# A change to a kernel

A Trainium2 kernel in Tile. Each change is traced through the code before it is run; then its result is given, and at the end why.

## The inputs

From the reference program:

~~~python
D_MODEL = 1024
BATCH = 1
SEQ = 256
DEPTH = 2
HEAD_DIM = 64
NA_HEADS = 8
NA_WIDTH = NA_HEADS * HEAD_DIM
GRID_W = 64
NA_KH_MAX = 8
NA_KW = 16
NA_QCOLS = 16
NA_KCOLS = NA_QCOLS + NA_KW
SW_HEADS = 8
SW_KV_HEADS = 2
SW_GROUP = SW_HEADS // SW_KV_HEADS
SW_WIDTH = SW_HEADS * HEAD_DIM
SW_KV_WIDTH = SW_KV_HEADS * HEAD_DIM
SW_WINDOW = 128
SW_BLOCK = 128
ROT_DIM = HEAD_DIM // 4
ROPE_THETA = 500000.0
OFF_QNA = NA_WIDTH
OFF_KNA = 2 * NA_WIDTH
OFF_VNA = 3 * NA_WIDTH
OFF_QSW = OFF_VNA + SW_WIDTH
OFF_KSW = OFF_QSW + SW_KV_WIDTH
OFF_VSW = OFF_KSW + SW_KV_WIDTH
N_BRANCHES = 2
PROJ_COLS = OFF_VSW + N_BRANCHES * D_MODEL
D_FF_DENSE = 2816
N_EXPERTS = 8
TOP_K = 2
D_FF_EXPERT = 3584
N_DENSE_LAYERS = (DEPTH + 1) // 2
N_MOE_LAYERS = DEPTH // 2
DEEPNORM_ALPHA = (2 * DEPTH) ** 0.25
DEEPNORM_BETA = (8 * DEPTH) ** -0.25
LN_EPS = 1e-5
NEG_INF = -1e30
kernel_name = "hybrid_natten_swa_moe_deepnorm"
~~~

The reference program's inputs, by name, type and shape:

~~~text
x: float32 [1, 256, 1024]
emb_ln_g: float32 [1024]
emb_ln_b: float32 [1024]
w_in: float32 [2, 1024, 4352]
b_gate: float32 [2, 2048]
na_rpb: float32 [2, 8, 15, 31]
sw_sink: float32 [2, 8]
w_branch_na: float32 [2, 512, 1024]
w_branch_sw: float32 [2, 512, 1024]
w_out: float32 [2, 1024, 1024]
ln1_g: float32 [2, 1024]
ln1_b: float32 [2, 1024]
ffn_w_gate: float32 [1, 1024, 2816]
ffn_w_up: float32 [1, 1024, 2816]
ffn_w_down: float32 [1, 2816, 1024]
moe_router: float32 [1, 1024, 8]
moe_w_gate: float32 [1, 8, 1024, 3584]
moe_w_up: float32 [1, 8, 1024, 3584]
moe_w_down: float32 [1, 8, 3584, 1024]
ln2_g: float32 [2, 1024]
ln2_b: float32 [2, 1024]
~~~

## The kernel

This version passes the check below.

~~~python
import math
from contextlib import ExitStack
import numpy as np
import concourse.bass as bass
import concourse.tile as tile
from concourse import mybir
from concourse.bass import ds
from concourse._compat import with_exitstack
F32 = mybir.dt.float32
F32R = mybir.dt.float32r
BF16 = mybir.dt.bfloat16
I32 = mybir.dt.int32
AF = mybir.ActivationFunctionType
OP = mybir.AluOpType
AX = mybir.AxisListType
S, D, DEPTH = 256, 1024, 2
KC = D // 128
HD = 64
NH = 8
GRID_W, NA_KW = 64, 16
PROJ = 4352
FD, FE, NE = 2816, 3584, 8
ALPHA = (2 * DEPTH) ** 0.25
EPS = 1e-5
NEG = -1e30
RPB_R, RPB_C = 15, 31
EARLY, LAST, BIAS = 8, 3, 1
SLOTS = 128
C_COS, C_SIN, C_SWM, C_NAM, C_TRI, C_IOTA, C_J, C_LOW, C_ID, C_END = np.cumsum(
    [0, 16, 16, 512, 64, 128, 128, 128, 64, 128]).tolist()
def make_consts():
    c = np.zeros((128, C_END), np.float32)
    inv = np.float32(1.0) / (np.float32(500000.0) ** (np.arange(0, 16, 2, dtype=np.float32) / np.float32(16)))
    ang = np.arange(S, dtype=np.float32)[:, None] * inv[None, :].astype(np.float32)
    c[:, C_COS:C_SIN] = np.cos(ang).reshape(2, 128, 8).transpose(1, 0, 2).reshape(128, 16)
    c[:, C_SIN:C_SWM] = np.sin(ang).reshape(2, 128, 8).transpose(1, 0, 2).reshape(128, 16)
    q = np.arange(S)[:, None]
    k = np.arange(S)[None, :]
    m = np.where(np.abs(q - k) <= 128, 0.0, NEG).astype(np.float32)
    c[:, C_SWM:C_NAM] = m.reshape(2, 128, S).transpose(1, 0, 2).reshape(128, 512)
    qc = GRID_W - 1 - np.arange(128)[:, None] % GRID_W
    kc = np.arange(GRID_W)[None, :]
    st = np.clip(qc - NA_KW // 2, 0, GRID_W - NA_KW)
    c[:, C_NAM:C_TRI] = np.where((kc >= st) & (kc < st + NA_KW), 0.0, NEG)
    p = np.arange(128)
    c[:, C_TRI:C_IOTA] = (p[:, None] < p[None, :])
    c[:, C_IOTA:C_J] = p[None, :] + 1
    c[:, C_ID:C_END] = np.eye(128)
    c[p, C_J + p + 63 - 2 * (p % 64)] = 1.0
    c[:, C_LOW:C_ID] = (np.arange(8)[None, :] < np.arange(8)[:, None]).reshape(1, 64)
    return c
@with_exitstack
def tile_encoder(ctx: ExitStack, tc: tile.TileContext, x_in, emb_g, emb_b, w_in, b_gate, na_rpb, sw_sink,
                 w_bna, w_bsw, w_out, ln1_g, ln1_b, ffn_g, ffn_u, ffn_d, router, moe_g, moe_u, moe_d,
                 ln2_g, ln2_b, pcol_in, consts_in, out):
    nc = tc.nc
    pe, act, dve, pool = nc.tensor, nc.scalar, nc.vector, nc.gpsimd
    cp = ctx.enter_context(tc.tile_pool(name="consts", bufs=1))
    wp = ctx.enter_context(tc.tile_pool(name="weights", bufs=4))
    xp = ctx.enter_context(tc.tile_pool(name="xres", bufs=1))
    bp = ctx.enter_context(tc.tile_pool(name="branches", bufs=1))
    rp = ctx.enter_context(tc.tile_pool(name="route", bufs=1))
    sp = ctx.enter_context(tc.tile_pool(name="small", bufs=4))
    pp = ctx.enter_context(tc.tile_pool(name="psum", bufs=4, space=bass.MemoryType.PSUM))
    def mm_bank():
        return pp.tile([128, 512], F32, tag="mm", name="mm")
    def acc_bank(i):
        return pp.tile([128, 512], F32, tag=f"a{i}", name=f"a{i}", bufs=1)
    flip = [0]
    def tr_bank():
        flip[0] ^= 1
        return acc_bank(2 + flip[0])
    def y_bank():
        flip[0] ^= 1
        return acc_bank(flip[0])
    xt = xp.tile([128, 2, D], F32, name="x")
    xsrc = x_in[0].rearrange("(t p) d -> p t d", p=128)
    for n in range(2):
        nc.sync.dma_start(xt[:, 0, n * 512:(n + 1) * 512], xsrc[:, 0, n * 512:(n + 1) * 512])
    pcol = cp.tile([128, 96], F32, name="pcol")
    ident = cp.tile([128, 128], F32, name="ident")
    nc.sync.dma_start(ident, consts_in[:, C_ID:C_END])
    nc.sync.dma_start(pcol, pcol_in)
    nc.sync.dma_start(xt[:, 1], xsrc[:, 1])
    cst = cp.tile([128, C_ID], F32, name="cst")
    rev = cst[:, C_J:C_LOW]
    tri = cst[:, C_TRI:C_IOTA]
    iota = cst[:, C_IOTA:C_J]
    low = cst[:, C_LOW:C_ID].rearrange("p (e f) -> p e f", e=NE)
    cos = cst[:, C_COS:C_SIN].rearrange("p (t f) -> p t f", t=2)
    sin = cst[:, C_SIN:C_SWM].rearrange("p (t f) -> p t f", t=2)
    swm = cst[:, C_SWM:C_NAM].rearrange("p (t k) -> p t k", t=2)
    nam = cst[:, C_NAM:C_TRI]
    sinks = cp.tile([128, DEPTH, NH], F32, name="sinks")
    revr = cp.tile([128, 128], F32R, name="revr")
    def late_loads():
        nc.sync.dma_start(cst, consts_in[:, :C_ID])
        nc.sync.dma_start(sinks, sw_sink.rearrange("l h -> (l h)").partition_broadcast(128))
        dve.tensor_copy(revr, rev)
    eps = cp.tile([128, 1], F32, name="eps")
    dve.memset(eps, EPS)
    hold = []
    def hold_back(n, a, v):
        hold[:] = [n, a.ins, v.ins]
    splitters = []
    extra = []
    turn = [0]
    only_extra = [None]
    def raw_tile(room=None):
        turn[0] += 1
        if room or (room is None and len(extra) > 1 and turn[0] % 8 < 4):
            return extra[0].tile([128, 2048], F32, tag="xraw", name="xraw")
        return wp.tile([128, 2048], F32, tag="raw", name="raw")
    def load_w(src, a, b):
        raw = raw_tile(only_extra[0])[:, :a * b].rearrange("p (a b) -> p a b", a=a)
        nc.sync.dma_start(raw, src)
        hi = wp.tile([128, 2048], F32R, tag="hi", name="hi")[:, :a * b].rearrange("p (a b) -> p a b", a=a)
        lo = wp.tile([128, 2048], F32R, tag="lo", name="lo")[:, :a * b].rearrange("p (a b) -> p a b", a=a)
        behind, after = hold and hold[0] <= 0, hold[1:]
        if hold:
            hold[0] -= 1
            if hold[0] < -8:
                hold.clear()
        with ExitStack() as es:
            if behind:
                es.enter_context(tc.issue_after(after[0]))
            act.activation(hi, raw, AF.Copy)
        with ExitStack() as es:
            if behind:
                es.enter_context(tc.issue_after(after[1]))
            (splitters.pop() if splitters else dve).tensor_sub(lo, raw, hi)
        return hi, lo
    def mm3(o, lh, ll, rh, rl, first, last):
        pe.matmul(o, lh, rh, start=first, stop=False)
        pe.matmul(o, lh, rl, start=False, stop=False)
        pe.matmul(o, ll, rh, start=False, stop=last)
    sq = []
    def ln_stats(v):
        st = sp.tile([128, 2, 6], F32, name="bnst")
        mv = sp.tile([128, 2], F32, name="bnmv")
        rs = sp.tile([128, 1], F32, name="bnrs")
        for i in range(2):
            dve.bn_stats(st[:, i], v[:, i * 512:(i + 1) * 512])
        dve.bn_aggr(mv, st)
        sq[:] = [act.activation(rs, mv[:, 1:2], AF.Sqrt, bias=eps)]
        dve.reciprocal(rs, rs)
        return mv[:, 0:1], rs
    def ln_norm(v):
        mean, rs = ln_stats(v)
        return sq[0], dve.tensor_scalar(v, v, mean, rs, op0=OP.subtract, op1=OP.mult)
    def bcast(v, eng=pool):
        g = xp.tile([128, D], F32, tag="gb", name="gb", bufs=1)
        eng.dma_start(g, v.partition_broadcast(128))
        return g
    def ln_apply(x, g, bsrc, eng):
        for t in range(2):
            eng.tensor_mul(x[:, t], x[:, t], g)
        b = bcast(bsrc)
        for t in range(2):
            last = eng.tensor_add(x[:, t], x[:, t], b)
        return last
    def ln_col(ln, c):
        return pcol[:, ln * 16 + c:ln * 16 + c + 1], pcol[:, ln * 16 + 8 + c:ln * 16 + 9 + c]
    def new_xT():
        return (xp.tile([128, KC, S], F32R, tag="xTh", name="xTh"),
                xp.tile([128, KC, S], F32R, tag="xTl", name="xTl"))
    def to_xT(x, ln, t, hi, lo, full=None, share=False):
        tk = slice(t * 128, (t + 1) * 128)
        for c4 in range(2):
            cs = slice(4 * c4, 4 * c4 + 4)
            ps = mm_bank().rearrange("p (c s) -> p c s", c=4)
            for i in range(4):
                c = 4 * c4 + i
                pe.transpose(ps[:, i], x[:, t, c * 128:(c + 1) * 128], ident)
            if full is not None:
                f = full[:, cs, tk]
            else:
                f = sp.tile([128, 4, 128], F32, tag="xTf", name="xTf", bufs=2)
            for i in range(4):
                g, b = ln_col(ln, 4 * c4 + i)
                if (full is not None or share) and i % 2:
                    dve.tensor_scalar(f[:, i], ps[:, i], g, b, op0=OP.mult, op1=OP.add)
                else:
                    act.activation(f[:, i], ps[:, i], AF.Identity, bias=b, scale=g)
            if full is None:
                dve.tensor_copy(hi[:, cs, tk], f)
                dve.tensor_sub(lo[:, cs, tk], f, hi[:, cs, tk])
    def finish(x, accs, t):
        for n in range(2):
            sl = x[:, t, n * 512:(n + 1) * 512]
            dve.scalar_tensor_tensor(sl, sl, ALPHA, accs[2 * t + n], op0=OP.mult, op1=OP.add)
        a, v = ln_norm(x[:, t])
        if t:
            hold_back(3, a, v)
    def mixer(l, xh, xl, rest, x, mp, close_attention, early):
        ap = open_pool("att%d" % l, 1, "right")
        win = w_in[l].rearrange("(c p) n -> p c n", p=128)
        def load_cols(c0, n):
            return [load_w(win[:, kh * 4:kh * 4 + 4, c0:c0 + n], 4, n) for kh in range(2)]
        def proj_x(ws, n, t, evict):
            ps = mm_bank()[:, :n]
            tk = slice(t * 128, (t + 1) * 128)
            for c in range(KC):
                wh, wl = ws[c // 4]
                mm3(ps, xh[:, c, tk], xl[:, c, tk], wh[:, c % 4], wl[:, c % 4], c == 0, c == 7)
            evict(t, ps)
        def proj_w(c0, evict):
            wh, wl = load_w(win[:, :, c0:c0 + 256], 8, 256)
            ps = mm_bank().rearrange("p (m s) -> p m s", m=2)
            for m in range(2):
                for c in range(KC):
                    cs = slice(m * 128, (m + 1) * 128)
                    mm3(ps[:, m], wh[:, c, cs], wl[:, c, cs], xh[:, c], xl[:, c], c == 0, c == 7)
            evict(ps)
        qksw = ap.tile([128, 2, 10, HD], F32, tag="qksw", name="qksw")
        vsw = ap.tile([128, 2, 2, HD], F32, name="vsw")
        vna = ap.tile([128, 2, NH, HD], F32, name="vna")
        qkT = ap.tile([128, 2, 4, S], F32, tag="qkT", name="qkT")
        qsT = ap.tile([128, 4, S], F32, name="qsT")
        ksT = ap.tile([128, 2, S], F32, name="ksT")
        gates = [mp.tile([128, 2, S], F32, tag="gm", name="gate", bufs=8) for _ in range(8)]
        def ev_kv(t, ps):
            act.activation(qksw[:, t, 8:10].rearrange("p h d -> p (h d)"), ps[:, :128], AF.Copy)
            act.activation(vsw[:, t].rearrange("p h d -> p (h d)"), ps[:, 128:256], AF.Copy)
        def ev_q(t, ps):
            act.activation(qksw[:, t, 0:8].rearrange("p h d -> p (h d)"), ps, AF.Copy, scale=0.125)
        def ev_vna(t, ps):
            act.activation(vna[:, t].rearrange("p h d -> p (h d)"), ps, AF.Copy)
        if l == 0:
            splitters[:] = [dve, pool]
        wkv, wq = load_cols(2048, 256), load_cols(1536, 512)
        if l == 0:
            late_loads()
        for t in range(2):
            if t:
                last = rest()
            proj_x(wkv, 256, t, ev_kv)
            proj_x(wq, 512, t, ev_q)
        wv = load_cols(1024, 512)
        for t in range(2):
            proj_x(wv, 512, t, ev_vna)
        x1, x2 = qksw[:, :, :, 0:8], qksw[:, :, :, 8:16]
        cb = cos[:, :, None, :].to_broadcast([128, 2, 10, 8])
        sb = sin[:, :, None, :].to_broadcast([128, 2, 10, 8])
        rope = ap.tile([128, 3, 2, 10, 8], F32, tag="pt", name="rope", bufs=2)
        ra, rb, rc = (rope[:, i] for i in range(3))
        dve.tensor_mul(ra, x1, cb)
        dve.tensor_mul(rb, x2, sb)
        dve.tensor_mul(rc, x1, sb)
        dve.tensor_sub(x1, ra, rb)
        dve.tensor_mul(ra, x2, cb)
        dve.tensor_add(x2, ra, rc)
        kdup = ap.tile([128, 2, 2, 2, HD], F32, tag="pt", name="kdup", bufs=2)
        for i in range(2):
            dve.tensor_copy(kdup[:, :, :, i], qksw[:, :, 8:10])
        for c2 in range(3):
            ps = tr_bank().rearrange("p (c s) -> p c s", c=2)
            for i in range(2):
                for t in range(2):
                    ts = slice(t * 128, (t + 1) * 128)
                    src = qksw[:, t, 4 * c2 + 2 * i:4 * c2 + 2 * i + 2] if c2 < 2 else kdup[:, t, i]
                    pe.transpose(ps[:, i, ts], src.rearrange("p h d -> p (h d)"), ident)
            act.activation(qsT[:, 2 * c2:2 * c2 + 2] if c2 < 2 else ksT, ps, AF.Copy)
        def scores(c, qT, kT, sc, add, sink):
            nm = sp.tile([128, 4], F32, name="nm")
            src = []
            if add is None:
                nbh = ap.tile([128, 2, 2, S], F32R, tag="qksw", name="nbh")
            pss = [mm_bank().rearrange("p (t s) -> p t s", t=2) for _ in range(2)]
            if add is None:
                for i in range(2):
                    nbl = sp.tile([128, 2, S], F32R, tag="xTf", name="nbl", bufs=2)
                    act.activation(nbh[:, i], sc[:, i], AF.Copy)
                    dve.tensor_sub(nbl, sc[:, i], nbh[:, i])
                    pe.matmul(pss[i], revr, nbh[:, i], start=True, stop=False)
                    pe.matmul(pss[i], revr, nbl, start=False, stop=False)
            for qt in range(2):
                for i in range(2):
                    pr = slice(i * 64, (i + 1) * 64)
                    pe.matmul(pss[i][:, qt], qT[pr, qt * 128:(qt + 1) * 128], kT[pr], start=add is not None,
                              stop=add is not None or qt == 1)
            for i in range(2):
                ps = pss[i]
                if add is None:
                    dve.reduce_max(nm[:, 2 * i:2 * i + 2], ps, axis=AX.X)
                    src += [ps[:, 0], ps[:, 1]]
                else:
                    dve.tensor_add(sc[:, i], ps, add)
            sc4 = sc.rearrange("p i t s -> p (i t) s")
            den = sp.tile([128, 4], F32, name="den")
            rec = sp.tile([128, 4], F32, name="rec")
            if add is not None:
                src = [sc4[:, j] for j in range(4)]
                dve.reduce_max(nm, sc4, axis=AX.X)
            if sink is not None:
                sk = sink.to_broadcast([128, 2, 2])
                dve.tensor_tensor(nm.rearrange("p (i t) -> p i t", i=2), nm.rearrange("p (i t) -> p i t", i=2), sk,
                                  op=OP.max)
            dve.tensor_scalar(nm, nm, -1.0, None, op0=OP.mult)
            for j in range(4):
                act.activation(sc4[:, j], src[j], AF.Exp, bias=nm[:, j:j + 1], accum_out=den[:, j:j + 1])
            if sink is not None:
                es = sp.tile([128, 4], F32, name="es")
                dve.tensor_tensor(es.rearrange("p (i t) -> p i t", i=2), nm.rearrange("p (i t) -> p i t", i=2), sk,
                                  op=OP.add)
                act.activation(es, es, AF.Exp)
                dve.tensor_add(den, den, es)
            dve.reciprocal(rec, den)
            dve.tensor_mul(sc4, sc4, rec[:, :, None].to_broadcast([128, 4, S]))
        def attend(sc, v, yh, yl):
            pts = []
            for i in range(2):
                ps = tr_bank().rearrange("p (k s) -> p k s", k=2)
                for kc in range(2):
                    for qt in range(2):
                        pe.transpose(ps[:, kc, qt * 128:(qt + 1) * 128], sc[:, i, qt, kc * 128:(kc + 1) * 128], ident)
                pt = ap.tile([128, 2, S], F32, tag="pt", name="pt", bufs=2)
                act.activation(pt, ps, AF.Copy)
                pts.append(pt)
            def out():
                yb = y_bank()[:, :S]
                for kc in range(2):
                    for i in range(2):
                        pe.matmul(yb[i * 64:(i + 1) * 64], v(kc, i), pts[i][:, kc], start=kc == 0, stop=kc == 1)
                act.activation(yh, yb, AF.Copy)
                dve.tensor_sub(yl, yb, yh)
            return out
        sw = bp.tile([128, 2, 4, S], F32R, tag="br0", name="sw")
        na = bp.tile([128, 2, 4, S], F32R, tag="br1", name="na")
        swh, swl, nah, nal = sw[:, 0], sw[:, 1], na[:, 0], na[:, 1]
        def sw_scores(c):
            sc = ap.tile([128, 2, 2, S], F32, tag="sc", name="sc", bufs=3)
            scores(c, qsT[:, c], ksT[:, c // 2], sc, swm, sinks[:, l, 2 * c:2 * c + 2, None])
            return lambda: attend(sc, lambda kc, i: vsw[:, kc, c // 2], swh[:, c], swl[:, c])
        def na_bias(c):
            sc = ap.tile([128, 2, 2, S], F32, tag="sc", name="nb", bufs=3)
            for qt in range(2):
                for r in range(2):
                    for i in range(2):
                        off = ((l * NH + 2 * c + i) * RPB_R + 7 - 2 * qt - r) * RPB_C + 15 - 63
                        src = bass.AP(tensor=na_rpb.tensor, offset=na_rpb.offset + off,
                                      ap=[[1, 64], [RPB_C, 4], [1, 64]])
                        pool.dma_start(sc[r * 64:(r + 1) * 64, i, qt].rearrange("p (k c) -> p k c", k=4), src)
            v = sc.rearrange("p i t (k c) -> p (i t k) c", k=4)
            pool.tensor_add(v, v, nam[:, None, :].to_broadcast([128, 16, 64]))
            return sc
        def na_scores(c, sc):
            scores(c, qkT[:, 0, c], qkT[:, 1, c], sc, None, None)
            return lambda: attend(sc, lambda kc, i: vna[:, kc, 2 * c + i], nah[:, c], nal[:, c])
        def ev_qk(c):
            return lambda ps: act.activation(qkT[:, c // 2, 2 * (c % 2):2 * (c % 2) + 2], ps, AF.Copy,
                                             scale=0.125 if c < 2 else 1.0)
        def ev_gate(j):
            def ev(ps):
                for m in range(2):
                    b, g = divmod(2 * j + m, 8)
                    act.activation(gates[g][:, b], ps[:, m], AF.Identity,
                                   bias=pcol[:, 64 + l * 16 + 2 * j + m:65 + l * 16 + 2 * j + m])
            return ev
        turned, out, nbs = None, None, {}
        for u in range(12):
            proj_w(u * 256 if u < 4 else 2304 + (u - 4) * 256, ev_qk(u) if u < 4 else ev_gate(u - 4))
            if out:
                out()
            scored = sw_scores(u) if u < 4 else na_scores(u - 4, nbs.pop(u - 4)) if u < 8 else None
            out = turned and turned()
            turned = scored
            if BIAS <= u < BIAS + 4:
                with tc.issue_after(last.ins):
                    nbs[u - BIAS] = na_bias(u - BIAS)
        close_attention(ap)
        for g in gates:
            act.activation(g, g, AF.Sigmoid)
        merged = []
        for n in range(2):
            ws = [load_w(wb[l].rearrange("(c p) n -> p c n", p=128)[:, :, n * 512:(n + 1) * 512], 4, 512)
                  for wb in (w_bna, w_bsw)]
            for mi in range(4):
                m = n * 4 + mi
                cs = slice(mi * 128, (mi + 1) * 128)
                ps = mm_bank().rearrange("p (b s) -> p b s", b=2)
                for b, (yh, yl) in enumerate(((nah, nal), (swh, swl))):
                    wh, wl = ws[b]
                    for c in range(4):
                        mm3(ps[:, b], wh[:, c, cs], wl[:, c, cs], yh[:, c], yl[:, c], c == 0, c == 3)
                tm = sp.tile([128, 2, S], F32, tag="xTf", name="tm", bufs=2)
                dve.tensor_mul(tm, ps, gates[m])
                dve.tensor_add(tm[:, 0], tm[:, 0], tm[:, 1])
                mg = mp.tile([128, 2, S], F32R, tag="gm", name="merged", bufs=8)
                act.activation(mg[:, 0], tm[:, 0], AF.Copy)
                dve.tensor_sub(mg[:, 1], tm[:, 0], mg[:, 0])
                merged.append(mg)
        wo = w_out[l].rearrange("(c p) n -> p c n", p=128)
        wos = [[load_w(wo[:, kh * 4:kh * 4 + 4, n * 512:(n + 1) * 512], 4, 512) for kh in range(2)] for n in range(2)]
        accs = [acc_bank(i) for i in range(4)]
        for t in range(2):
            tk = slice(t * 128, (t + 1) * 128)
            for n in range(2):
                for c in range(KC):
                    if t and 8 * n + c >= EARLY and (8 * n + c - EARLY) % 2 == 0:
                        next(early, None)
                    wh, wl = wos[n][c // 4]
                    mm3(accs[2 * t + n], merged[c][:, 0, tk], merged[c][:, 1, tk], wh[:, c % 4], wl[:, c % 4], c == 0, c == 7)
            finish(x, accs, t)
    pools = {}
    def open_pool(name, bufs, side):
        es = ExitStack()
        p = es.enter_context(tc.tile_pool(name=name, bufs=bufs, side=side, reuse_waits="tile"))
        pools[name] = es
        return p
    def dense_ffn(x, xh, xl, rest, fp, early):
        wg = ffn_g[0].rearrange("(c p) n -> p c n", p=128)
        wu = ffn_u[0].rearrange("(c p) n -> p c n", p=128)
        wd = ffn_d[0].rearrange("(c p) n -> p c n", p=128)
        accs = [acc_bank(i) for i in range(4)]
        NJ = FD // 256
        def load_gu(j):
            return [load_w(w[:, :, j * 256:(j + 1) * 256], 8, 256) for w in (wg, wu)]
        def new_h():
            return (fp.tile([128, 2, S], F32R, name="hh", bufs=4), fp.tile([128, 2, S], F32R, name="hl", bufs=4))
        def first():
            ws = load_gu(0)
            hh, hl = new_h()
            hts = []
            for t in range(2):
                if t:
                    yield
                tk = slice(t * 128, (t + 1) * 128)
                ps = mm_bank().rearrange("p (b s) -> p b s", b=2)
                for b, (wh, wl) in enumerate(ws):
                    for c in range(KC):
                        mm3(ps[:, b], xh[:, c, tk], xl[:, c, tk], wh[:, c], wl[:, c], c == 0, c == 7)
                h = fp.tile([128, S], F32, name="h", bufs=3)
                act.activation(h, ps[:, 0], AF.Silu)
                dve.tensor_mul(h, h, ps[:, 1])
                hts.append(h)
            yield hh, hl
            for t, h in enumerate(hts):
                tk = slice(t * 128, (t + 1) * 128)
                ps = mm_bank().rearrange("p (m s) -> p m s", m=4)[:, 0:2]
                for m in range(2):
                    pe.transpose(ps[:, m], h[:, m * 128:(m + 1) * 128], ident)
                act.activation(hh[:, :, tk], ps, AF.Copy)
                dve.tensor_sub(hl[:, :, tk], ps, hh[:, :, tk])
            yield
        def gate_up(j):
            ws = load_gu(j)
            hh, hl = new_h()
            for m in range(2):
                cs = slice(m * 128, (m + 1) * 128)
                ps = mm_bank().rearrange("p (b s) -> p b s", b=2)
                for b, (wh, wl) in enumerate(ws):
                    for c in range(KC):
                        mm3(ps[:, b], wh[:, c, cs], wl[:, c, cs], xh[:, c], xl[:, c], c == 0, c == 7)
                h = fp.tile([128, S], F32, name="h", bufs=3)
                act.activation(h, ps[:, 0], AF.Silu)
                dve.tensor_mul(h, h, ps[:, 1])
                act.activation(hh[:, m], h, AF.Copy)
                dve.tensor_sub(hl[:, m], h, hh[:, m])
            return hh, hl
        def load_d(j):
            return load_w(wd[:, 2 * j:2 * j + 2], 2, 1024)
        def down(j, t, h, d):
            tk = slice(t * 128, (t + 1) * 128)
            (hh, hl), (dh, dl) = h, d
            for n in range(2):
                ns = slice(n * 512, (n + 1) * 512)
                for m in range(2):
                    mm3(accs[2 * t + n], hh[:, m, tk], hl[:, m, tk], dh[:, m, ns], dl[:, m, ns],
                        j == 0 and m == 0, j == NJ - 1 and m == 1)
        steps = first()
        next(steps)
        rest()
        hs = [next(steps)]
        for j in range(1, NJ):
            hs.append(gate_up(j))
            if j == 1:
                next(steps)
            if j <= NJ - LAST:
                d = load_d(j - 1)
                for t in range(2):
                    down(j - 1, t, hs[j - 1], d)
        ds_ = [load_d(j) for j in range(NJ - LAST, NJ)]
        for t in range(2):
            for j in range(NJ - LAST, NJ):
                if t and j == NJ - 1:
                    next(early)
                down(j, t, hs[j], ds_[j - NJ + LAST])
            finish(x, accs, t)
    nxt = []
    def early(ln):
        nxt[:] = new_xT()
        yield to_xT(xt, ln, 0, *nxt, share=ln == 0)
    def rest(ln, g, b):
        def part():
            to_xT(xt, ln, 1, *xT)
            return ln_apply(xt, emb if ln == 0 else bcast(g), b, pool)
        return part
    first = ln_norm(xt[:, 0])
    with tc.issue_after(first[1].ins):
        second = ln_norm(xt[:, 1])
    next(early(0))
    xT = list(nxt)
    with tc.issue_after(second[0].ins):
        emb = bcast(emb_g, act)
    with tc.tile_pool(name="mix0", bufs=1) as mp:
        mixer(0, *xT, rest(0, emb_g, emb_b), xt, mp, lambda ap: pools["att0"].close(), early(1))
    xT = list(nxt)
    with tc.tile_pool(name="ffn0", bufs=1) as fp:
        dense_ffn(xt, *xT, rest(1, ln1_g[0], ln1_b[0]), fp, early(2))
    xT = list(nxt)
    rt = {}
    def prefetch_room(ap):
        pools["att1"].close()
        extra.append(open_pool("wextra", 4, "right"))
        ctx.push(pools["wextra"])
        rt["wr"] = wr = xp.tile([128, KC, 32], F32, tag="gb", name="wr", bufs=1)
        pool.memset(wr, 0.0)
        pool.dma_start(wr[:, :, 0:NE], router[0].rearrange("(c p) e -> p c e", p=128))
    ones = rp.tile([128, 128], BF16, name="ones")
    pool.memset(ones, 1.0)
    trib = rp.tile([128, 128], BF16, name="trib")
    pool.tensor_copy(trib, tri)
    lg = rp.tile([128, 2, NE], F32, name="lg")
    rank = rp.tile([128, 2, NE], F32, name="rank")
    Ab = rp.tile([128, 2, NE], BF16, name="Ab")
    A = rp.tile([128, 2, NE], F32, name="A")
    pos = rp.tile([128, 2, NE], F32, name="pos")
    cnt_f = rp.tile([128, NE], F32, name="cnt_f")
    def route(t):
        tk = slice(t * 128, (t + 1) * 128)
        if not t:
            rt["xth"] = bp.tile([128, 2, D], F32R, tag="br0", name="xth")
            rt["xtl"] = bp.tile([128, 2, D], F32R, tag="br1", name="xtl")
            rt["xfull"] = xp.tile([128, KC, S], F32, tag="xTh", name="xfull")
        xth, xtl, xfull = rt["xth"], rt["xtl"], rt["xfull"]
        to_xT(xt, 3, t, None, None, full=xfull)
        act.activation(xth[:, t], xt[:, t], AF.Copy)
        (dve if t else pool).tensor_sub(xtl[:, t], xt[:, t], xth[:, t])
        yield
        ps = mm_bank()
        for c in range(KC):
            r = slice(32 * (c % 4), 32 * (c % 4) + 32)
            pe.matmul(ps[r, :128], rt["wr"][:, c], xfull[:, c, tk], start=c < 4, stop=c >= 4)
        lgT = sp.tile([128, 128], F32, tag="xTf", name="lgT", bufs=2)
        dve.tensor_copy(lgT, ps[:, :128])
        yield
        ps = mm_bank()[:, :128]
        pe.transpose(ps, lgT, ident)
        dve.tensor_reduce(lg[:, t], ps.rearrange("p (g e) -> p e g", g=4)[:, 0:NE], axis=AX.X, op=OP.add)
        gt = sp.tile([128, NE, NE], F32, tag="xTf", name="gt", bufs=2)
        eq = rp.tile([128, NE, NE], F32, name="eq")
        this = lg[:, t, :, None].to_broadcast([128, NE, NE])
        other = lg[:, t, None, :].to_broadcast([128, NE, NE])
        dve.tensor_tensor(eq, other, this, op=OP.is_equal)
        dve.tensor_tensor(gt, other, this, op=OP.is_gt)
        dve.tensor_tensor(eq, eq, low, op=OP.mult)
        dve.tensor_add(gt, gt, eq)
        dve.tensor_reduce(rank[:, t], gt, axis=AX.X, op=OP.add)
        dve.tensor_scalar(Ab[:, t], rank[:, t], 1.5, None, op0=OP.is_lt)
        dve.tensor_scalar(A[:, t], rank[:, t], 1.5, None, op0=OP.is_lt)
        yield
        ps = mm_bank()
        if t:
            pe.matmul(ps[:, 0:8], ones, Ab[:, 0], start=True, stop=False)
        pe.matmul(ps[:, 0:8], trib, Ab[:, t], start=not t, stop=True)
        if t:
            pe.matmul(ps[:, 8:16], ones, Ab[:, 0], start=True, stop=False)
            pe.matmul(ps[:, 8:16], ones, Ab[:, 1], start=False, stop=True)
        dve.scalar_tensor_tensor(pos[:, t], ps[:, :8], 1.0, A[:, t], op0=OP.add, op1=OP.mult)
        if t:
            act.activation(cnt_f, ps[:, 8:16], AF.Copy)
        yield
    with tc.tile_pool(name="mix1", bufs=1, reuse_waits="tile") as mp:
        mixer(1, *xT, rest(2, ln2_g[0], ln2_b[0]), xt, mp, prefetch_room, route(0))
    ep = ctx.enter_context(tc.tile_pool(name="moe", bufs=1, reuse_waits="tile"))
    xth, xtl = rt["xth"], rt["xtl"]
    hold_act = []
    def route_weights():
        oh = [ep.tile([128, 2, NE], F32, name=f"oh{i}") for i in range(2)]
        v = [ep.tile([128, 2], F32, name=f"v{i}") for i in range(2)]
        tmp = ep.tile([128, 2, NE], F32, name="rt_tmp")
        for i in range(2):
            dve.tensor_scalar(oh[i], rank, float(i), None, op0=OP.is_equal)
            dve.tensor_mul(tmp, oh[i], lg)
            dve.reduce_sum(v[i], tmp, axis=AX.X)
        w1 = ep.tile([128, 2], F32, name="w1")
        e2 = v[1]
        dve.tensor_sub(e2, v[1], v[0])
        with tc.issue_after(hold_act[-1].ins):
            act.activation(e2, e2, AF.Exp)
        dve.tensor_scalar(w1, e2, 1.0, None, op0=OP.add)
        dve.reciprocal(w1, w1)
        dve.tensor_mul(e2, e2, w1)
        comb = ep.tile([128, 2, NE], F32, name="comb")
        dve.tensor_mul(comb, oh[0], w1[:, :, None].to_broadcast([128, 2, NE]))
        dve.tensor_mul(tmp, oh[1], e2[:, :, None].to_broadcast([128, 2, NE]))
        dve.tensor_add(comb, comb, tmp)
        cmax = ep.tile([128, 1], F32, name="cmax")
        dve.reduce_max(cmax, cnt_f, axis=AX.X)
        cmi = ep.tile([128, 1], I32, name="cmi")
        dve.tensor_copy(cmi, cmax)
        return comb, cmi
    def gather(S_sel, n, bank=lambda c2: mm_bank()):
        gh = xp.tile([128, KC, 256], F32R, tag="xTh", name="geh")[:, :, :n]
        gl = xp.tile([128, KC, 256], F32R, tag="xTl", name="gel")[:, :, :n]
        pss = {}
        def token_tile(c2, t):
            if not t:
                pss[c2] = bank(c2).rearrange("p (c s) -> p c s", c=2)[:, :, :n]
            for i in range(2):
                c = 2 * c2 + i
                for k, src in enumerate((xth, xtl)):
                    pe.matmul(pss[c2][:, i], src[:, t, c * 128:(c + 1) * 128], S_sel[:, t], start=i + k + t == 0,
                              stop=i + k + t == 3)
        def out(c2):
            cs = slice(2 * c2, 2 * c2 + 2)
            f = sp.tile([128, 2, S], F32, tag="xTf", name="gef", bufs=2)[:, :, :n]
            for i in range(2):
                g, b = ln_col(3, 2 * c2 + i)
                a = act.activation(f[:, i], pss[c2][:, i], AF.Identity, bias=b, scale=g)
            dve.tensor_copy(gh[:, cs], f)
            dve.tensor_sub(gl[:, cs], f, gh[:, cs])
            return a
        def step(c2):
            for t in range(2):
                token_tile(c2, t)
            return out(c2)
        return gh, gl, [lambda c2=c2: step(c2) for c2 in range(KC // 2)], (token_tile, out)
    def select(S_sel, sl, pcols, base, ts=(0, 1)):
        for t in ts:
            if base:
                dve.tensor_scalar(S_sel[:, t, sl], iota, float(base), pcols(t), op0=OP.add, op1=OP.is_equal)
            else:
                dve.tensor_scalar(S_sel[:, t, sl], iota, pcols(t), None, op0=OP.is_equal)
    NJ = FE // 512
    def expert_start(S_sel):
        ST = ep.tile([128, S], F32R, name="ST", bufs=2)
        ps = tr_bank()
        for t in range(2):
            pe.transpose(ps[:, t * 128:(t + 1) * 128], S_sel[:, t].bitcast(F32), ident)
        dve.tensor_copy(ST, ps[:, :S])
        return ST
    def gate_up(wg, wu, gh, gl, j):
        pss = []
        for w in (wg, wu):
            ps = mm_bank()
            for kh in range(2):
                wh, wl = load_w(w[:, kh * 4:kh * 4 + 4, j * 512:(j + 1) * 512], 4, 512)
                for k in range(4):
                    c = kh * 4 + k
                    mm3(ps, gh[:, c], gl[:, c], wh[:, k], wl[:, k], c == 0, c == 7)
            pss.append(ps)
        h = ep.tile([128, 512], F32, name="eh", bufs=2)
        act.activation(h, pss[0], AF.Silu)
        dve.tensor_mul(h, h, pss[1])
        return h
    def h_split(h):
        ps = tr_bank()
        for m in range(4):
            pe.transpose(ps[:, m * 128:(m + 1) * 128], h[:, m * 128:(m + 1) * 128], ident)
        hh = ep.tile([128, 512], F32R, tag="ehh", name="ehh", bufs=2)
        hl = ep.tile([128, 512], F32R, tag="ehl", name="ehl", bufs=2)
        act.activation(hh, ps, AF.Copy)
        dve.tensor_sub(hl, ps, hh)
        return hh, hl
    def down(wd, hh, hl, yb, j, between=()):
        between = list(between)
        for dhf in range(2):
            dh, dl = load_w(wd[:, 4 * j + 2 * dhf:4 * j + 2 * dhf + 2], 2, 1024)
            for k in range(2):
                m = 2 * dhf + k
                ms = slice(m * 128, (m + 1) * 128)
                for n in range(2):
                    ns = slice(n * 512, (n + 1) * 512)
                    mm3(yb[n], hh[:, ms], hl[:, ms], dh[:, k, ns], dl[:, k, ns],
                        j == 0 and m == 0, j == NJ - 1 and m == 3)
                if between:
                    between.pop(0)()
    def expert_out(yb):
        yh = ep.tile([128, 2, 512], F32R, name="yeh")
        yl = xp.tile([128, 2, 512], F32R, tag="gb", name="yel", bufs=1)
        for n in range(2):
            act.activation(yh[:, n], yb[n], AF.Copy)
            dve.tensor_sub(yl[:, n], yb[n], yh[:, n])
        return yh, yl
    def expert_end(ST, ys, ccols):
        for t in range(2):
            tk = slice(t * 128, (t + 1) * 128)
            for n in range(2):
                ns = slice(n * 512, (n + 1) * 512)
                ps = mm_bank()
                pe.matmul(ps, ST[:, tk], ys[0][:, n], start=True, stop=False)
                pe.matmul(ps, ST[:, tk], ys[1][:, n], start=False, stop=True)
                dve.scalar_tensor_tensor(xt[:, t, ns], ps, ccols(t), xt[:, t, ns], op0=OP.mult, op1=OP.add)
    mgv = moe_g[0].rearrange("e (c p) n -> p e c n", p=128)
    muv = moe_u[0].rearrange("e (c p) n -> p e c n", p=128)
    mdv = moe_d[0].rearrange("e (c p) n -> p e c n", p=128)
    def pair_select(Sp, pi, ts=(0, 1)):
        for i in range(2):
            e = 2 * pi + i
            select(Sp, slice(i * 128, (i + 1) * 128), lambda t: pos[:, t, e:e + 1], 0, ts)
    def pair_start(pi):
        Sp = ep.tile([128, 2, 256], F32R, name="Sp", bufs=2)
        pair_select(Sp, pi)
        gh, gl, steps, _ = gather(Sp, 256)
        return Sp, (gh, gl), steps
    extra.append(True)
    turn[0] = -1
    splitters[:] = [pool, pool, pool, dve]
    Sp = ep.tile([128, 2, 256], F32R, name="Sp", bufs=2)
    pair_select(Sp, 0, (0,))
    gh, gl, _, (gather_tile, gather_out) = gather(Sp, 256, acc_bank)
    for c2 in range(KC // 2):
        gather_tile(c2, 0)
    for _ in route(1):
        pass
    pair_select(Sp, 0, (1,))
    for c2 in range(KC // 2):
        gather_tile(c2, 1)
        hold_act[:] = [gather_out(c2)]
    pair = Sp, (gh, gl), None
    hold.clear()
    comb, cmi = route_weights()
    ln_apply(xt, bcast(ln1_g[1]), ln1_b[1], pool)
    for t in range(2):
        pool.tensor_scalar(xt[:, t], xt[:, t], ALPHA, None, op0=OP.mult)
    late = None
    ends = []
    for e in range(NE):
        Sp, (gh, gl), _ = pair
        hs = slice(e % 2 * 128, e % 2 * 128 + 128)
        for j in range(NJ):
            h = gate_up(mgv[:, e], muv[:, e], gh[:, :, hs], gl[:, :, hs], j)
            steps = []
            if j == NJ - 1 and e % 2 and e + 1 < NE:
                pair = pair_start(e // 2 + 1)
                steps = pair[2]
            if late:
                late(steps)
            if j == 1 and ends:
                ends.pop()()
            if j == 0:
                ST = expert_start(Sp[:, :, hs])
                yb = [acc_bank(n) for n in range(2)]
            def late(between, e=e, j=j, h=h, ST=ST, yb=yb):
                hh, hl = h_split(h)
                down(mdv[:, e], hh, hl, yb, j, between)
                if j == NJ - 1:
                    ys = expert_out(yb)
                    ends.append(lambda: expert_end(ST, ys, lambda t: comb[:, t, e:e + 1]))
    late([])
    ends.pop()()
    gbf = raw_tile(False)
    gf, bf = gbf[:, :D], gbf[:, D:]
    pool.dma_start(gf, ln2_g[1].partition_broadcast(128))
    pool.dma_start(bf, ln2_b[1].partition_broadcast(128))
    cnt = nc.values_load(cmi[0:1, 0:1], min_val=0, max_val=S)
    with tc.If(cnt > SLOTS):
        only_extra[0] = True
        with tc.For_i(0, NE, 1) as e:
            pe_col = ep.tile([128, 2, 1], F32, name="pe_col")
            ce_col = ep.tile([128, 2, 1], F32, name="ce_col")
            dve.tensor_copy(pe_col, pos[:, :, ds(e, 1)])
            dve.tensor_copy(ce_col, comb[:, :, ds(e, 1)])
            Sp = ep.tile([128, 2, 256], F32R, name="Sp", bufs=2)
            select(Sp, slice(0, 128), lambda t: pe_col[:, t], SLOTS)
            gh, gl, steps, _ = gather(Sp[:, :, 0:128], 128)
            for step in steps:
                step()
            wg, wu, wd = (w[:, ds(e, 1)].rearrange("p e c n -> p (e c) n") for w in (mgv, muv, mdv))
            ST = expert_start(Sp[:, :, 0:128])
            yb = [acc_bank(n) for n in range(2)]
            for j in range(NJ):
                hh, hl = h_split(gate_up(wg, wu, gh, gl, j))
                down(wd, hh, hl, yb, j)
            expert_end(ST, expert_out(yb), lambda t: ce_col[:, t])
    ov = out[0].rearrange("(t p) d -> p t d", p=128)
    for t in range(2):
        mean, rs = ln_stats(xt[:, t])
        for n in range(2):
            ns = slice(n * 512, (n + 1) * 512)
            v = xt[:, t, ns]
            dve.scalar_tensor_tensor(v, v, mean, gf[:, ns], op0=OP.subtract, op1=OP.mult)
            dve.scalar_tensor_tensor(v, v, rs, bf[:, ns], op0=OP.mult, op1=OP.add)
            nc.sync.dma_start(ov[:, t, ns], v)
_INS = ["x", "emb_ln_g", "emb_ln_b", "w_in", "b_gate", "na_rpb", "sw_sink", "w_branch_na", "w_branch_sw", "w_out",
        "ln1_g", "ln1_b", "ffn_w_gate", "ffn_w_up", "ffn_w_down", "moe_router", "moe_w_gate", "moe_w_up",
        "moe_w_down", "ln2_g", "ln2_b"]
_OUTS = [((1, S, D), "float32")]
def kernel(**inputs):
    import numpy as _np
    import concourse.bacc as _bacc
    import concourse.tile as _tile
    from concourse import mybir as _mybir
    from concourse.bass_utils import run_bass_kernel_spmd as _run
    nc = _bacc.Bacc("TRN2", target_bir_lowering=False, num_devices=1)
    arrays, args = {}, []
    cols = [inputs["emb_ln_g"], inputs["emb_ln_b"]]
    for w, l in (("ln1", 0), ("ln2", 0), ("ln1", 1)):
        cols += [inputs[w + "_g"][l], inputs[w + "_b"][l]]
    cols += [v for v in inputs["b_gate"]]
    laid = {"consts": make_consts(),
            "pcol": _np.ascontiguousarray(_np.concatenate([_np.asarray(v).reshape(-1, 128) for v in cols]).T)}
    for name in _INS + ["pcol", "consts"]:
        a = laid[name] if name in laid else _np.ascontiguousarray(inputs[name])
        arrays[f"in_{name}_dram"] = a
        args.append(nc.dram_tensor(f"in_{name}_dram", a.shape, _mybir.dt.from_np(a.dtype), kind="ExternalInput").ap())
    for i, (shape, dtype) in enumerate(_OUTS):
        dt = _mybir.dt.from_np(_np.dtype(dtype))
        args.append(nc.dram_tensor(f"out_{i}_dram", shape, dt, kind="ExternalOutput").ap())
    with _tile.TileContext(nc) as tc:
        tile_encoder(tc, *args)
    r = _run(nc, [arrays], core_ids=[0])
    return r.results[0]["out_0_dram"]
~~~

## The check

Each version is built for the chip and then run in the instruction-level simulator with its race detector on. The run must end, and the outputs must be finite and agree with the reference within bounds. A version can fail by a data race, a semaphore race, a deadlock, NaN or inf, wrong values, a read of memory that it has not written, or a refusal by the build. The simulator fills memory that was never written with NaN and refuses most reads of bytes that still belong to an earlier tile. Tile gives a tile its slot at its first write; tiles of one tag take their slots in the order in which the code first writes them, while other ready work may be reordered; a deadlock over slots is found when the kernel is built. The race detector takes semaphore waits and drains, with what follows from them, as order. Queue order serves between TensorE's matmuls and transposes, except in the row-tile case below; on another engine it does not order a compute instruction's write after an earlier compute instruction's read, whatever the distance. It also counts as data races, when nothing orders them, two engines on one PSUM bank and 32-partition quadrant, reads included; two matmuls from different row tiles of one tiling mode into one bank and quadrant; and two Pool instructions in which different Q7 cores both read or both write the same 16 partitions, the cores being counted from each operand's start partition. A wait on an engine's compute instruction covers its earlier compute instructions. Most reads of SBUF or PSUM bytes last written under another tensor's name are refused, padding included.

## Change 1, to the kernel above

~~~diff
--- before.py
+++ after.py
@@ -24,7 +24,7 @@
 EPS = 1e-5
 NEG = -1e30
 RPB_R, RPB_C = 15, 31
-EARLY, LAST, BIAS = 8, 3, 1
+EARLY, LAST = 8, 3
 SLOTS = 128
 C_COS, C_SIN, C_SWM, C_NAM, C_TRI, C_IOTA, C_J, C_LOW, C_ID, C_END = np.cumsum(
     [0, 16, 16, 512, 64, 128, 128, 128, 64, 128]).tolist()
@@ -265,7 +265,7 @@
             nm = sp.tile([128, 4], F32, name="nm")
             src = []
             if add is None:
-                nbh = ap.tile([128, 2, 2, S], F32R, tag="qksw", name="nbh")
+                nbh = xp.tile([128, 2, 2, S], F32R, tag="gb", name="nbh", bufs=1)
             pss = [mm_bank().rearrange("p (t s) -> p t s", t=2) for _ in range(2)]
             if add is None:
                 for i in range(2):
@@ -333,14 +333,17 @@
             scores(c, qsT[:, c], ksT[:, c // 2], sc, swm, sinks[:, l, 2 * c:2 * c + 2, None])
             return lambda: attend(sc, lambda kc, i: vsw[:, kc, c // 2], swh[:, c], swl[:, c])
         def na_bias(c):
-            sc = ap.tile([128, 2, 2, S], F32, tag="sc", name="nb", bufs=3)
+            if c:
+                sc = ap.tile([128, 2, 2, S], F32, tag="sc", name="nb", bufs=3)
+            else:
+                sc = ap.tile([128, 2, 2, S], F32, tag="qksw", name="nb0")
             for qt in range(2):
                 for r in range(2):
                     for i in range(2):
                         off = ((l * NH + 2 * c + i) * RPB_R + 7 - 2 * qt - r) * RPB_C + 15 - 63
                         src = bass.AP(tensor=na_rpb.tensor, offset=na_rpb.offset + off,
                                       ap=[[1, 64], [RPB_C, 4], [1, 64]])
-                        pool.dma_start(sc[r * 64:(r + 1) * 64, i, qt].rearrange("p (k c) -> p k c", k=4), src)
+                        act.dma_start(sc[r * 64:(r + 1) * 64, i, qt].rearrange("p (k c) -> p k c", k=4), src)
             v = sc.rearrange("p i t (k c) -> p (i t k) c", k=4)
             pool.tensor_add(v, v, nam[:, None, :].to_broadcast([128, 16, 64]))
             return sc
@@ -357,7 +360,7 @@
                     act.activation(gates[g][:, b], ps[:, m], AF.Identity,
                                    bias=pcol[:, 64 + l * 16 + 2 * j + m:65 + l * 16 + 2 * j + m])
             return ev
-        turned, out, nbs = None, None, {}
+        turned, out, nbs = None, None, {c: na_bias(c) for c in range(2)}
         for u in range(12):
             proj_w(u * 256 if u < 4 else 2304 + (u - 4) * 256, ev_qk(u) if u < 4 else ev_gate(u - 4))
             if out:
@@ -365,9 +368,8 @@
             scored = sw_scores(u) if u < 4 else na_scores(u - 4, nbs.pop(u - 4)) if u < 8 else None
             out = turned and turned()
             turned = scored
-            if BIAS <= u < BIAS + 4:
-                with tc.issue_after(last.ins):
-                    nbs[u - BIAS] = na_bias(u - BIAS)
+            if u in (3, 4):
+                nbs[u - 1] = na_bias(u - 1)
         close_attention(ap)
         for g in gates:
             act.activation(g, g, AF.Sigmoid)
~~~

### Trace

1. Hunks, in order.
 - The constant `BIAS` goes.
 - `nbh` moves from the attention pool, tag "qksw", to `xp`, tag "gb", one slot.
 - `na_bias(0)` takes its tile from tag "qksw" as `nb0`; c = 1, 2, 3 stay on tag "sc" with three slots. The bias loads move from `pool.dma_start` to `act.dma_start`.
 - `nbs` starts filled with c = 0 and 1, ahead of the loop.
 - In the loop the bias is made at u = 3 (c = 2) and u = 4 (c = 3), without `issue_after(last.ins)`.

2. Names. `BIAS` was read only in the removed loop lines. `xp`, `act`, `l` and `ap` are visible inside `scores` and `na_bias`, and no parameter there shadows them. `last` is still assigned by `last = rest()` and is now unused, which is harmless. `na_bias` is defined before the `nbs` line, and `cst`, which holds `nam`, was loaded by `late_loads()` in layer 0.

3. Indices of `nbs`. The pops are `nbs.pop(u - 4)` for u = 4..7, so keys 0, 1, 2, 3. Keys 0 and 1 exist before u = 0; key 2 is made at u = 3 and key 3 at u = 4. The pop of 2 is at u = 6 and of 3 at u = 7. No key is missing or made twice.

4. Can tag "sc" run out of slots? First writes in code order: nb1, sc0, sc1, sc2, sc3, nb2, nb3.
 - nb1, sc0 (u = 0) and sc1 (u = 1) fill three slots.
 - sc2 at u = 2 needs sc0 released. Its last readers are the transposes in `attend`, emitted by `turned()` at u = 1, which is earlier.
 - sc3 at u = 3 needs sc1, attended at u = 2.
 - nb2 at u = 3 comes after `out = turned and turned()`, which at u = 3 attends sc2; that slot is free.
 - nb3 at u = 4 comes after the same line, which attends sc3.
 - nb1 is held until u = 6 and nobody later needs its slot.
 Every tile that must be released has its last reader earlier in the code, so code order itself is a schedule without a cycle.

5. Tag "qksw", one slot in the attention pool: `qksw`, then `nb0`. The readers of `qksw` are the rope operations, the `kdup` copies and the six pairs of transposes in the `c2` loop; all stand above the `nbs` line. The slot is 2·10·64·4 = 5120 bytes and `nb0` needs 2·2·256·4 = 4096. The old `nbh` no longer wants this slot, which matters: `nb0` lives to the `attend` at u = 5 and would otherwise have blocked `nbh` in `na_scores(0)`. That collision is removed by the second hunk.

6. Does `nb0` get all its bytes written under its own name before a read? The loads cover r = 0, 1 (partitions 0-63 and 64-127), i = 0, 1, qt = 0, 1, each 4 by 64 = 256 columns. That is the whole 128 by 1024 elements. `pool.tensor_add(v, v, ...)` then reads exactly those; the 1024 bytes left of the old tile are not touched.

7. Tag "gb", one slot, 4096 bytes. `nbh` is also 4096, so there is no growth. Layer 0 order: `emb`, the `b` in `ln_apply`, then `nbh` at u = 4, 5, 6, 7, then the two broadcasts of the dense layer's `rest`. Layer 1: ln2 g, ln2 b, four `nbh`, then `wr` in `prefetch_room`.
 - First `nbh`: waits for the two Pool adds that read `b`, emitted within `rest()` at t = 1 of the projection.
 - Each next `nbh`: waits for the `revr` matmuls of the previous u, emitted earlier.
 - `wr`: allocated in `close_attention(ap)` after the loop, so after the last `nbh` matmul. The memset and router load of `wr` come after all four, and no `nbh` follows while `wr` lives through `route(1)`.
 - `bcast(ln1_g[0])` follows mixer 0 in the code.
 No interleaving of long-lived "gb" tiles occurs.

8. Contents of `nbh`. `act.activation(nbh[:, i], sc[:, i], AF.Copy)` writes each half before `pe.matmul(pss[i], revr, nbh[:, i], ...)` reads it. The tile is F32R as before, in SBUF, legal for both engines.

9. Is a DMA from the ScalarE queue legal here? The Trainium skill's DMA page says DMAs issued from ACT are HWDGE, and that casts and accumulates need GpSimd. Source and destination are both F32, plain copies, not transposes. The source overlaps itself with steps 1, 31, 1; that page allows a source to repeat. Each destination element is named once, and the SBUF side steps partitions in dim 0 only. 64 partitions with 4 runs each give 256 runs spread over 16 engines, far below 65,535. Offsets: the smallest, l = 0, c = 0, i = 0, qt = r = 1, is 4·31 − 48 = 76; the largest end is 232·31 − 48 + 63 + 93 + 63 = 7363, below 2·8·15·31 = 7440.

10. Can the in-order ScalarE queue, now holding waits for slots, lock up? The `nb0` load waits on transposes into a2/a3 banks; the third bank use needs the ScalarE evacuation of the first, `act.activation(qsT...)`, which precedes the load in code. The `nb2` load waits on the sc2 transposes, whose Exp activations precede it. Reordering only places work whose needs are already placed, and code order satisfies them all. The loads' readers, `pool.tensor_add` and then the na scores, come later.

11. What did `issue_after(last.ins)` protect? It put Pool's bias work behind the last `ln_apply` add. Without it a bias add may sit ahead of `ln_apply` on Pool. Does that make a cycle with "gb"? The adds of nb0 and nb1 need their loads, `nam`, and for nb0 the `qksw` release; that release depends on `proj_x`, which reads `xh`, `xl` from `to_xT`, not from `ln_apply`. nb2 needs sc2, and sw scores use no `nbh`. nb3 needs sc3's release, likewise an sw tile. So no bias add depends on `nbh` or on the "gb" release, and no cycle forms. The data order among load, add and Exp remains a tracked dependence.

12. Races. Writes of loads into reused slots follow tracked releases, with completion semaphores. Pool's adds all start at partition 0, so each Q7 core keeps its own partitions. No PSUM bank changes hands. Values: the same biases reach the same heads, `na_bias(c)` to `na_scores(c)`.

13. Weighing. No fault was found. The riskiest new access is `nbh` in the shared "gb" slot, between the `b` broadcast and `wr`; it is closed by `close_attention(ap)` standing after the loop and by the `ln_apply` adds standing before it. Next is `nb0` over `qksw`, closed by the `c2` loop standing above the `nbs` line. The forecast is that the version should build, run and agree with the reference.

Verdict before the run: it passes the check (chance of passing: 88 in 100).

### Result

The version passed the check.

## Why change 1 passed

A near version deadlocked:

~~~text
DeadlockException: Deadlock detected!
Tile gb_2071 (needed by I-2072, InstDMACopy from kernel.py::153) is waiting for a slot of tag 'gb' (without tag= or offset=, a tile's tag is its name) of pool 'xres' (bufs=1); all of that tag's slots are held by gb_2067.
Tile sc_783 (needed by I-791, InstTensorTensor from kernel.py::288) is waiting for a slot of tag 'sc' (without tag= or offset=, a tile's tag is its name) of pool 'att0' (bufs=3); all of that tag's slots are held by nb_493, nb_598, nb_710.
[cut]
~~~

From that version to this one:

~~~diff
--- before.py
+++ after.py
@@ -25,5 +25,5 @@
 NEG = -1e30
 RPB_R, RPB_C = 15, 31
-EARLY, LAST, BIAS = 8, 3, 0
+EARLY, LAST = 8, 3
 SLOTS = 128
 C_COS, C_SIN, C_SWM, C_NAM, C_TRI, C_IOTA, C_J, C_LOW, C_ID, C_END = np.cumsum(
@@ -266,5 +266,5 @@
             src = []
             if add is None:
-                nbh = ap.tile([128, 2, 2, S], F32R, tag="qksw", name="nbh")
+                nbh = xp.tile([128, 2, 2, S], F32R, tag="gb", name="nbh", bufs=1)
             pss = [mm_bank().rearrange("p (t s) -> p t s", t=2) for _ in range(2)]
             if add is None:
@@ -334,5 +334,8 @@
             return lambda: attend(sc, lambda kc, i: vsw[:, kc, c // 2], swh[:, c], swl[:, c])
         def na_bias(c):
-            sc = ap.tile([128, 2, 2, S], F32, tag="sc", name="nb", bufs=3)
+            if c:
+                sc = ap.tile([128, 2, 2, S], F32, tag="sc", name="nb", bufs=3)
+            else:
+                sc = ap.tile([128, 2, 2, S], F32, tag="qksw", name="nb0")
             for qt in range(2):
                 for r in range(2):
@@ -358,5 +361,5 @@
                                    bias=pcol[:, 64 + l * 16 + 2 * j + m:65 + l * 16 + 2 * j + m])
             return ev
-        turned, out, nbs = None, None, {}
+        turned, out, nbs = None, None, {c: na_bias(c) for c in range(2)}
         for u in range(12):
             proj_w(u * 256 if u < 4 else 2304 + (u - 4) * 256, ev_qk(u) if u < 4 else ev_gate(u - 4))
@@ -366,6 +369,6 @@
             out = turned and turned()
             turned = scored
-            if BIAS <= u < BIAS + 4:
-                nbs[u - BIAS] = na_bias(u - BIAS)
+            if u in (3, 4):
+                nbs[u - 1] = na_bias(u - 1)
         close_attention(ap)
         for g in gates:
~~~

The place most easily broken is tag "sc", three slots, shared by sliding-window scores and bias tiles. A bias tile lives until its `attend` transposes, at u = 5 to 8.

The near version, with `BIAS` 0, made four bias tiles at u = 0 to 3, all on "sc". The message says `sc_783` waits while `nb_493`, `nb_598` and `nb_710` hold every slot. By count that is the tile of `sw_scores(3)`, blocked at `dve.tensor_add(sc[:, i], ps, add)`.

The first bias tile is freed only by transposes into `tr_bank()` tiles at u = 5. The sc3 transposes, at u = 4, use the same one-slot tags a2 and a3 and come first in code. Tiles of one tag are first written in code order (the check's rule), so the cycle closes. The `gb_2071` wait is likely downstream.

Here `tag="qksw", name="nb0"` takes one bias tile off "sc", and `if u in (3, 4)` delays c = 2 and 3 until sc2 and sc3 have been attended. Only nb1 is held early, so sc0 to sc3 rotate through two slots.

`nbh` had to leave "qksw": it is written from nb0, which would hold that single slot. On "gb" its neighbours are the layer-norm broadcasts and `wr`, none live together with it in code order.

The trace in hindsight. Steps 4 and 5 decided it: the hand count on "sc", and `nbh` leaving the slot that nb0 now holds. One count in step 5 is false: of the six pairs of transposes in the `c2` loop only the first four read `qksw`, since at `c2` = 2 the source is `kdup`; so the `nb0` load does not wait on the third bank use that step 10 brings in. Neither conclusion changes. Step 13 ranked "gb" as the riskiest access, while the near run's fault centred on "sc", which step 4 had closed. Step 7 names only the `revr` matmuls as what the next `nbh` waits for; `dve.tensor_sub(nbl, sc[:, i], nbh[:, i])` also reads it, equally earlier in code. Step 10's "Reordering only places work whose needs are already placed" rests on a guess about the builder. The pass settles for the build and simulator that "gb" and the ScalarE loads do not lock up, and that no race is reported; chip behaviour is not run.

To carry over. When long-lived tiles are prefetched into a tag shared with short-lived ones, count the slots trip by trip, and check that each release depends only on work earlier in code, including the first-write order of other tags such as the transpose banks.
